# A change to a kernel

A Trainium2 kernel in Tile. Each change is traced through the code before it is run; then its result is given, and at the end why.

## The inputs

From the reference program:

~~~python
D_MODEL = 2048
BATCH = 1
SEQ = 256
DEPTH = 2
N_MIXERS = 2
N_CONV_LAYERS = (DEPTH + N_MIXERS - 1) // N_MIXERS
N_ATTN_LAYERS = DEPTH // N_MIXERS
CONV_WIDTH = 31
DIFF_HEADS = 8
DIFF_HEAD_DIM = D_MODEL // (2 * DIFF_HEADS)
DIFF_V_DIM = 2 * DIFF_HEAD_DIM
D_FF = 4 * D_MODEL
ROPE_THETA = 10000.0
Q_BLOCK = 128
DEEPNORM_ALPHA = (2.0 * DEPTH) ** 0.25
DEEPNORM_BETA = (8.0 * DEPTH) ** -0.25
LN_EPS = 1e-5
RMS_EPS = 1e-5
LAMBDA_PARAM_STD = 0.1
MAX_POS_OFFSET = 1024
kernel_name = "hybrid_conformer_conv_diff_attn_deepnorm_adaln"
~~~

The reference program's inputs, by name, type and shape:

~~~text
x: float32 [1, 256, 2048]
c: float32 [1, 2048]
positions: int32 [1, 256]
ada_w: float32 [2, 2048, 12288]
ada_b: float32 [2, 12288]
ln_mix_g: float32 [2, 2048]
ln_mix_b: float32 [2, 2048]
ln_ffn_g: float32 [2, 2048]
ln_ffn_b: float32 [2, 2048]
conv_pw1_w: float32 [1, 2048, 4096]
conv_pw1_b: float32 [1, 4096]
conv_dw_w: float32 [1, 31, 2048]
conv_dw_b: float32 [1, 2048]
conv_ln_g: float32 [1, 2048]
conv_ln_b: float32 [1, 2048]
conv_pw2_w: float32 [1, 2048, 2048]
conv_pw2_b: float32 [1, 2048]
attn_qkv_w: float32 [1, 2048, 6144]
attn_lq1: float32 [1, 128]
attn_lk1: float32 [1, 128]
attn_lq2: float32 [1, 128]
attn_lk2: float32 [1, 128]
attn_subln_g: float32 [1, 256]
attn_o_w: float32 [1, 2048, 2048]
mlp_w1: float32 [2, 2048, 8192]
mlp_b1: float32 [2, 8192]
mlp_w2: float32 [2, 8192, 2048]
mlp_b2: float32 [2, 2048]
~~~

## The kernel

This version passes the check below. Parts that the changes do not touch are left out, as marked.

~~~python
import math
from contextlib import ExitStack
import numpy as np
import concourse.bass as bass
import concourse.tile as tile
from concourse import mybir
from concourse._compat import with_exitstack
from concourse.masks import make_identity
F32 = mybir.dt.float32
F32R = mybir.dt.float32r
I32 = mybir.dt.int32
AF = mybir.ActivationFunctionType
ALU = mybir.AluOpType
AX = mybir.AxisListType
PSUM = bass.MemoryType.PSUM
P = 128
D = 2048
S = 256
NT = S // P
KC = D // P
DFF = 4 * D
NG = 512
CW = 31
PAD = CW - 1
HD = 128
DEPTH = 2
RES = (0, 1)
ROT = (2, 3)
# ... lines 29 to 35 stand in the diff
AHEAD = 4
POOL_LO = (3,)
U_WAIT = 2
POOL_LEAD = (1,2,3)
POOL_TAIL = (-1,-3)
GF_LOAD = 16
M2 = (196, 207)
M1 = (3,17)
LATE_AT = 7
GF_USE = (2,0,1,1)
ACT_B = (0, 2)
# ... lines 47 to 53 stand in the diff
N_RAW = 4
# ... lines 55 to 60 stand in the diff
LN_EPS = 1e-5
RMS_EPS = 1e-5
LAMBDA_INIT = 0.8 - 0.6 * math.exp(-0.3 * 1)
NEG = -1e30
SH_M, SC_M, G_M, SH_F, SC_F, G_F = range(6)
TWO_PI = 2.0 * math.pi
C1 = 6.28125
C2 = float(np.float32(np.floor((TWO_PI - C1) * 2.0 ** 21) / 2.0 ** 21))
C3 = float(np.float32(TWO_PI - C1 - C2))
MAGIC = 1.5 * 2.0 ** 23
PI_IN = 3.1415925
@with_exitstack
def trunk(
    ctx: ExitStack,
    tc: tile.TileContext,
    x, c, positions, ada_w, ada_b, ln_mix_g, ln_mix_b, ln_ffn_g, ln_ffn_b,
    conv_pw1_w, conv_pw1_b, conv_dw_w, conv_dw_b, conv_ln_g, conv_ln_b,
    conv_pw2_w, conv_pw2_b, attn_qkv_w, attn_lq1, attn_lk1, attn_lq2, attn_lk2,
    attn_subln_g, attn_o_w, mlp_w1, mlp_b1, mlp_w2, mlp_b2, inv_freq, out,
):
    nc = tc.nc
    const = ctx.enter_context(tc.tile_pool(name="const", bufs=1))
    big = ctx.enter_context(tc.tile_pool(name="big", bufs=1))
    wraw = ctx.enter_context(tc.tile_pool(name="wraw", bufs=N_RAW))
    wsp = ctx.enter_context(tc.tile_pool(name="wsp", bufs=N_SP))
    work = ctx.enter_context(tc.tile_pool(name="work", bufs=2))
    small = ctx.enter_context(tc.tile_pool(name="small", bufs=2))
    dram = ctx.enter_context(tc.tile_pool(name="dram", bufs=2, space=bass.MemoryType.DRAM))
    early = ExitStack()
    araw = early.enter_context(tc.tile_pool(name="araw", bufs=2))
    econv = early.enter_context(tc.tile_pool(name="econv", bufs=1))
    late = {}
    ps_mm = ctx.enter_context(tc.tile_pool(name="ps_mm", bufs=4, space=PSUM))
    ps_tp = [early.enter_context(tc.tile_pool(name="ps_tp", bufs=3, space=PSUM))]
    ps_ada = early.enter_context(tc.tile_pool(name="ps_ada", bufs=1, space=PSUM))
    def tp_tile(name):
        return ps_tp[0].tile([P, 512], F32, tag="tp", name=name)
    def mm_bank(name):
        return ps_mm.tile([P, NG], F32, tag="mm", name=name)
    ident = const.tile([P, P], F32, name="ident")
    make_identity(nc, ident)
    ones = const.tile([P, P], F32, name="ones")
    nc.gpsimd.memset(ones, 1.0)
    neg_half = const.tile([P, 1], F32, name="neg_half")
    nc.gpsimd.memset(neg_half, -0.5)
    def inv_sqrt(dst, src, n):
        nc.gpsimd.tensor_tensor(dst, src, neg_half.broadcast_to([P, n]), op=ALU.pow)
    def load_rows(rows_list, name, queue=None):
        rt = work.tile([P, P], F32, tag="S", name=f"rows_{name}", bufs=3)
        o = 0
        for r in rows_list:
            (queue or nc.scalar).dma_start(rt[o:o + r.shape[0], :], r)
            o += r.shape[0]
        return rt[:o, :]
    def as_cols(rt, name):
        n = rt.shape[0]
        pt = tp_tile(f"pt_{name}")
        nc.tensor.transpose(out=pt[:, :n], in_=rt, identity=ident[:n, :n])
# ... lines 119 to 145 stand in the diff
    nc.vector.tensor_tensor(cond, cond, cT, op=ALU.mult)
    condr = const.tile([P, KC, 32], F32, tag="early1", name="condr")
    nc.vector.tensor_copy(condr, cond.unsqueeze(2).broadcast_to([P, KC, 32]))
    z = big.tile([P, NT, D], F32, name="z")
    ticks, put_off, trailing = [0], [], []
    def defer(n, fn):
        put_off.append((ticks[0] + n, fn))
    def tick(n=1):
        ticks[0] += n
        due = [f for d, f in put_off if d <= ticks[0]]
        put_off[:] = [(d, f) for d, f in put_off if d > ticks[0]]
        for f in due:
            f()
        flush()
    def flush():
        while trailing:
            trailing.pop(0)()
    adab = []
    mods = {}
    def mod_tile(i, v):
        return const.tile([P, KC], F32, name=f"mod_{i}_{v}")
    def ada_raw(name, first):
        if first:
            n_raw[0] += 1
            if n_raw[0] % 4 in (3, 0):
                return ux[:, n_raw[0] % 4 // 3 * 2048:(n_raw[0] % 4 // 3 + 1) * 2048]
        return araw.tile([P, 2048], F32, tag="araw", name=name)
    n_raw = [0]
    ux = big.tile([P, 4096], F32, tag="uTh", name="conv_ux")
    def slice_tiles(i, v, f0, nf, first):
        n0, w = (v * KC + f0) * P, nf * P
        per = 2048 // w
        av = ada_w[i].rearrange("(kc p) n -> p kc n", p=P)
        def load(a):
            t = ada_raw(f"aw_{i}_{v}_{f0}_{a}", first)
            tv = t.rearrange("p (j n) -> p j n", n=w)
            nc.sync.dma_start(tv, av[:, per * a:per * (a + 1), n0:n0 + w])
            return tv
        return load, per, w
    def ada_slice_dve_steps(i, v, f0, nf, m, first=True):
        st = {}
        load, per, w = slice_tiles(i, v, f0, nf, first)
        def finish():
            pt = tp_tile(f"apt_{i}_{v}_{f0}")
            for f in range(nf):
                nc.tensor.matmul(pt[:, f:f + 1], lhsT=st["acc"][:, f * P:(f + 1) * P], rhs=ones[:, 0:1],
                                 start=True, stop=True)
            nc.vector.tensor_tensor(m[:, f0:f0 + nf], pt[:, :nf], adab[i][:, v * KC + f0:v * KC + f0 + nf],
                                    op=ALU.add)
            if f0 + nf == KC:
                mods[(i, v)] = m
        def step(a):
            wv = st.pop(a, None)
            if wv is None:
                wv = load(a)
            for kc in range(a * per, (a + 1) * per):
                if kc == 0 and w > NG:
                    pool, tag = ((econv, "acc0") if f0 == 0 else (work, "bc_gb"))
                    st["acc"] = pool.tile([P, 2 * NG], F32, tag=tag, name=f"aacc_{i}_{v}_{f0}", bufs=1)
                elif kc == 0:
                    st["acc"] = work.tile([P, NG], F32, tag="C", name=f"aacc_{i}_{v}_{f0}")[:, :w]
                if kc == 0:
                    nc.vector.tensor_scalar(st["acc"], wv[:, 0, :], cond[:, 0:1], None, ALU.mult)
# ... lines 209 to 211 left out
            if kc == KC - 1 and not first:
                defer(DVE_WAIT, finish)
        steps = [lambda a=a: step(a) for a in range(KC // per)]
        if first:
            return [lambda a=a: st.update({a: load(a)}) for a in range(KC // per)], steps, finish
        return steps
    def ada_slice_steps(i, v, f0, nf, m, first=False, apart=False):
        st = {}
        load, per, w = slice_tiles(i, v, f0, nf, first)
        def finish():
# ... lines 222 to 228 left out
            nc.vector.tensor_tensor(mf, mf, adab[i][:, v * KC + f0:v * KC + f0 + nf], op=ALU.add)
            if f0 + nf == KC:
                mods[(i, v)] = m
        def step(a):
# ... lines 233 to 241 left out
            if kc == KC - 1:
                st["rows"] = work.tile([P, NG], F32, tag="A", name=f"arow_{i}_{v}_{f0}")[:, :w]
                nc.scalar.copy(st["rows"], st["ps"])
                if not first:
                    defer(2, finish)
        steps = [lambda a=a: step(a) for a in range(KC // per)]
        if first:
            return [lambda a=a: st.update({a: load(a)}) for a in range(KC // per)], steps, finish
        if apart:
            return [lambda a=a: st.update({a: load(a)}) for a in range(KC // per)], steps
        return steps
    def ada_steps(i, v, q0=0, m=None):
        st = {}
        c0, nr = q0 * NG, 32 * (4 - q0)
        def step(kc):
            w = wraw.tile([P, 2048], F32, tag="raw", name=f"adaw_{i}_{v}_{kc}")[:, c0:]
# ... lines 258 to 264 left out
            if kc == KC - 1:
                st["m"] = m or mod_tile(i, v)
                def sums():
# ... lines 268 to 273 left out
                    defer(COL_WAIT, lambda: columns(rows))
                def columns(rows):
# ... lines 276 to 279 left out
                    for q in range(q0, 4):
                        nc.vector.tensor_tensor(st["m"][:, 4 * q:4 * q + 4],
                                                pt.rearrange("p (j n) -> p j n", j=4)[:, :, 32 * (q - q0)],
                                                adab[i][:, v * KC + 4 * q:v * KC + 4 * q + 4], op=ALU.add)
                    mods[(i, v)] = st["m"]
                defer(SUM_WAIT, sums)
# ... lines 286 to 308 left out
        assert all(iv in mods for iv in ivs), ivs
    def hT_pair(tag, name):
        hi = big.tile([P, KC, S], F32R, tag=tag + "h", name=name + "_hi")
        lo = big.tile([P, KC, S], F32R, tag=tag + "l", name=name + "_lo")
        return hi, lo
    def put_split(pair, c0, n, s0, ns, src, eng=None, trail=False):
# ... lines 315 to 317 left out
        nc.scalar.copy(h, src)
        def low():
            (eng or nc.vector).tensor_tensor(l, src, h.bitcast(F32), op=ALU.subtract)
        if trail:
            trailing.append(low)
        else:
            low()
    def to_featT(src, pair, mul, add, name, c2s):
        pts = {}
        for c2 in c2s:
            pts[c2] = tp_tile(f"{name}_t{c2}")
            for j in range(2):
                cc = 2 * c2 + j
                for t in range(NT):
                    nc.tensor.transpose(out=pts[c2][:, j * S + t * P: j * S + (t + 1) * P],
                                        in_=src[:, t, cc * P:(cc + 1) * P], identity=ident)
        def rest():
            for c2, pt in pts.items():
                h32 = work.tile([P, 2, S], F32, tag="B", name=f"{name}_h{c2}")
                for j in range(2):
                    cc = 2 * c2 + j
                    if j == 0:
                        nc.vector.tensor_scalar(h32[:, j, :], pt[:, j * S:(j + 1) * S],
                                                mul[:, cc:cc + 1], add[:, cc:cc + 1], ALU.mult, ALU.add)
                    else:
                        nc.scalar.activation(h32[:, j, :], pt[:, j * S:(j + 1) * S], AF.Identity,
                                             scale=mul[:, cc:cc + 1], bias=add[:, cc:cc + 1])
                put_split(pair, 2 * c2, 2, 0, S, h32)
        return rest
    def feat_t(src, pair, mul, add, t, name):
        def block(b):
            pt = tp_tile(f"{name}_t{t}{b}")
            h32 = work.tile([P, 4, P], F32, tag="B", name=f"{name}_h{t}{b}")
            for j in range(4):
                cc = 4 * b + j
                nc.tensor.transpose(out=pt[:, j * P:(j + 1) * P], in_=src[:, t, cc * P:(cc + 1) * P],
# ... lines 354 to 366 left out
    def load_raw(src, name):
        raw = wraw.tile([P, 2048], F32, tag="raw", name=f"w_{name}")[:, :src.shape[1] * NG]
        rv = raw.rearrange("p (a h n) -> p a h n", a=src.shape[1], h=src.shape[2])
        for h in range(src.shape[2]):
            raws["dma"] = nc.sync.dma_start(rv[:, :, h, :], src[:, :, h, :])
        return raw
    def split_raw(raw, name):
        parts = []
        per = 1024 // NG
        for q in range(raw.shape[1] // 1024):
            rq = raw[:, q * 1024:(q + 1) * 1024]
            hi = wsp.tile([P, 1024], F32R, tag="whi", name=f"wh_{name}_{q}")
# ... lines 379 to 385 left out
    def mm_parts(pss, pair, parts, kc0, first, last, ticking=True):
        hi, lo = pair
        for a, (wh, wl) in enumerate(parts):
            kc = kc0 + a
            for t in range(NT):
# ... lines 391 to 394 left out
                nc.tensor.matmul(pss[t], lhsT=xl, rhs=wh, start=False, stop=(kc == last))
            if a % 2 and ticking:
                tick()
    def group(pair, srcs, name, pump):
        pss = [mm_bank(f"{name}_ps{t}") for t in range(NT)]
        nk = sum(s.shape[1] for s in srcs)
        kc = 0
        for i, src in enumerate(srcs):
            parts = split_raw(load_raw(src, f"{name}_{i}"), f"{name}_{i}")
# ... lines 404 to 408 left out
    def add_group(key, pair, srcs, lead=False, tail=False, pump=None, start=None, pre_t=None, on_t=None,
# ... lines 410 to 415 left out
        per = srcs[0].shape[1]
        for blk in blocks:
# ... lines 418 to 420 left out
            jobs.append(dict(key=key, pair=pair, n=2 * len(blk), kc0=blk[0] * per, nk=per * len(srcs),
                             start=start if first else None, pre_t=pre_t if first else None, pre_done=False, prep=prep if first else None, on_t=on_t, bias=bias if first else None,
                             between=between if first else None))
            for i in blk:
                for q in range(2):
                    pool = ((lead and 2 * i + q in POOL_LEAD) or (tail and 2 * (i - len(srcs)) + q in POOL_TAIL)
                            or 2 * i + q in on_pool)
                    halves.append((f"{key}_{i}", srcs[i], q, pump, nc.gpsimd if pool else nc.vector))
    def fetch(n):
        while len(split) < min(n, len(halves)):
            name, src, q, pump, eng = halves[len(split)]
            if q == 0:
                raws["raw"] = wraw.tile([P, 2048], F32, tag="raw", name=f"w_{name}")
                raws["dma"] = nc.sync.dma_start(raws["raw"].rearrange("p (a n) -> p a n", a=src.shape[1]), src)
            rq = raws["raw"][:, q * 1024:(q + 1) * 1024]
            hi = wsp.tile([P, 1024], F32R, tag="whi", name=f"wh_{name}_{q}")
# ... lines 437 to 439 left out
            per = src.shape[1] // 2
            hv = hi.rearrange("p (a n) -> p a n", a=per)
            lv = lo.rearrange("p (a n) -> p a n", a=per)
            split.append([(hv[:, a, :], lv[:, a, :]) for a in range(per)])
            if q == 1 and pump is not None:
                pump()
    def run_jobs():
        banks, h = {}, 0
        for n, job in enumerate(jobs):
# ... lines 449 to 452 left out
            key, nk = job["key"], job["nk"]
            if job["kc0"] == 0:
                banks[key] = [mm_bank(f"{key}_ps{t}") for t in range(NT)]
            pss = banks[key]
            def half(j, t):
                steps = []
                kc0 = job["kc0"] + j * len(split[h])
                for a, (wh, wl) in enumerate(split[h + j]):
                    kc = kc0 + a
                    for tt in t:
# ... lines 463 to 467 left out
                        if kc == 0 and job["bias"] is not None:
                            for n, (sel, row) in enumerate(job["bias"]()):
# ... lines 470 to 474 left out
                        if kc == nk - 1 and job["on_t"] is not None:
                            steps.append(lambda tt=tt: job["on_t"](tt, pss[tt]))
                return steps
            if job["n"] == 2:
                for j in range(2):
# ... lines 480 to 482 left out
                    tick()
            else:
                fetch(h + 4)
                tail = []
                for t in range(NT):
                    if job["between"]:
                        job["between"](GF_USE[2 * t])
                    for j in range(4):
# ... lines 491 to 495 left out
                        if steps and t == 0:
                            tail = steps[0]() or []
                            nxt = jobs[n + 1] if n + 1 < len(jobs) else None
                            if nxt is not None and nxt["prep"] is not None:
                                tail.append(nxt["prep"])
# ... lines 501 to 518 left out
                        if j % 2:
                            tick()
# ... lines 521 to 539 left out
    def normalise(src, t, mv, rs, nb, js=range(4), on_act=False):
        for j in js:
            sl = slice(j * NG, (j + 1) * NG)
            if on_act:
                nc.scalar.activation(src[:, t, sl], src[:, t, sl], AF.Identity, scale=rs, bias=nb)
            else:
                nc.vector.tensor_scalar(src[:, t, sl], src[:, t, sl], mv[:, 0:1], rs, ALU.subtract, ALU.mult)
    def gate_bcast(m, name):
# ... lines 548 to 553 left out
        rows = work.tile([P, P], F32, tag="S", name=f"{name}_r", bufs=3)[:KC, :]
# ... lines 555 to 565 left out
    def base_x(g_row, b_row, name, first, step):
        def quarter(q):
            sl = slice(q * NG, (q + 1) * NG)
            gbr = work.tile([P, 2, NG], F32, tag="bc_gb", name=f"{name}_gb{q}", bufs=1)
            gr = bc_row(g_row[sl], f"{name}_g{q}", gbr[:, 0, :])
            if b_row is not None:
                br = bc_row(b_row[sl], f"{name}_b{q}", gbr[:, 1, :])
                nc.gpsimd.tensor_scalar(br, br, ALPHA, 0.0, ALU.mult, ALU.add)
            for t in range(NT):
                nc.gpsimd.tensor_tensor(z[:, t, sl], z[:, t, sl], gr, op=ALU.mult)
                if b_row is not None:
                    nc.gpsimd.tensor_tensor(z[:, t, sl], z[:, t, sl], br, op=ALU.add)
        for q in range(4):
            defer(first + step * q, lambda q=q: quarter(q))
    def base_bias(gb, b2, name, step, b_row=None):
        def quarter(q):
            sl = slice(q * NG, (q + 1) * NG)
            cst = bc_row(b2[sl], f"{name}_b2{q}")
            if b_row is not None:
                gbr = work.tile([P, 2, NG], F32, tag="bc_gb", name=f"{name}_br{q}", bufs=1)
                br = bc_row(b_row[sl], f"{name}_b{q}", gbr[:, 0, :])
                nc.gpsimd.tensor_scalar(br, br, ALPHA, 0.0, ALU.mult, ALU.add)
            nc.gpsimd.tensor_tensor(cst, cst, gb[:, sl], op=ALU.mult)
            if b_row is not None:
                nc.gpsimd.tensor_tensor(cst, cst, br, op=ALU.add)
            for t in range(NT):
                nc.gpsimd.tensor_tensor(z[:, t, sl], z[:, t, sl], cst, op=ALU.add)
        quarter(0)
        for q in range(1, 4):
            defer(step * q, lambda q=q: quarter(q))
    def add_gated(ps, gb, t, q, name):
        sl = slice(q * NG, (q + 1) * NG)
        tmp = work.tile([P, NG], F32, tag="C", name=name)
        nc.vector.tensor_tensor(tmp, ps, gb[:, sl], op=ALU.mult)
        nc.vector.tensor_tensor(z[:, t, sl], z[:, t, sl], tmp, op=ALU.add)
    def stats_tile(name):
        return [small.tile([P, 4, 6], F32, tag=f"st{t}", name=f"{name}_st{t}") for t in range(NT)]
    def h_scalars(g, b, sc, sh, scale, name):
        mul = small.tile([P, KC], F32, tag="hmul", name=f"{name}_mul", bufs=2)
        add = small.tile([P, KC], F32, tag="hadd", name=f"{name}_add", bufs=2)
        if g is None:
            nc.vector.tensor_scalar(mul, sc, 1.0, None, ALU.add)
            return mul, sh
        s1 = small.tile([P, KC], F32, tag="hs1", name=f"{name}_s1", bufs=2)
        nc.vector.tensor_scalar(s1, sc, 1.0, None, ALU.add)
        nc.vector.scalar_tensor_tensor(mul, g, 1.0 / scale, s1, ALU.mult, ALU.mult)
        nc.vector.tensor_tensor(add, b, s1, op=ALU.mult)
        nc.vector.tensor_tensor(add, add, sh, op=ALU.add)
        return mul, add
    UW = PAD + S + 1
    XW = 2 * UW - 3
    xs_buf = [ux[:, 0:4 * 2 * UW], econv.tile([P, 4 * 2 * UW], F32, name="conv_x")]
    xs_buf = [x_.rearrange("p (b s) -> p b s", b=4) for x_ in xs_buf]
    u_buf = [ux[:, (4 + i) * 2 * UW:(5 + i) * 2 * UW].rearrange("p (n s) -> p n s", n=2) for i in range(3)]
    vst = [small.tile([P, KC, 6], F32, tag=f"vst{t}", name=f"vst{t}", bufs=1) for t in range(NT)]
    pw1v = conv_pw1_w[0].rearrange("(kc p) (h n) -> p kc h n", p=P, h=2)
    def conv_done(ch, dst):
        def finish():
            pt = tp_tile(f"vt_{ch}")
            for t in range(NT):
                nc.tensor.transpose(out=pt[:, t * P:(t + 1) * P], in_=dst[:, t * P:(t + 1) * P],
                                    identity=ident)
            nc.scalar.copy(vtok[:, :, ch * P:(ch + 1) * P],
                           pt[:, :S].rearrange("p (t n) -> p t n", t=NT))
            for t in range(NT):
# ... lines 631 to 641 stand in the diff
                    nc.vector.tensor_copy(dst, src)
    def conv_taps(j):
        cs[j]["dg"] = dg = [[], []]
        for n in range(2):
            for hb in range(2):
                w = work.tile([P, 16, 32], F32, tag="CB"[n], name=f"conv_w_{j}_{n}_{hb}")
                nc.vector.tensor_tensor(
                    w, eye.unsqueeze(1).broadcast_to([P, 16, 32]),
                    wct[:, 2 * j + n, 4 * hb:4 * hb + 4].rearrange("p k b -> p (k b)").unsqueeze(2).broadcast_to([P, 16, 32]),
                    op=ALU.mult)
                dg[n].append(w)
    def conv_products(j, n):
        ch = 2 * j + n
        ps = tp_tile(f"cv_{ch}")
# ... lines 656 to 662 stand in the diff
        conv_done(ch, dst)
    n_conv = [0]
    def pump_conv():
        n_conv[0] += 1
        while 32 - len(dve_q) < ADA_T1 * n_conv[0] / (4 * (8 - len(RES + ROT))):
            pump_early(dve_q)
    def glu_copy(j, pss):
        cs[j]["ut"] = []
        for t in range(NT):
            u_t = work.tile([P, NG], F32, tag="A", name=f"utok_{j}_{t}")
            nc.scalar.copy(u_t, pss[t])
# ... lines 674 to 681 stand in the diff
        pa = tp_tile(f"pa_{j}")
        pg = tp_tile(f"pg_{j}")
        for cc in range(2):
            for t in range(NT):
                o = cc * S + t * P
                nc.tensor.transpose(out=pa[:, o:o + P], in_=ut[t][:, cc * P:(cc + 1) * P], identity=ident)
                nc.tensor.transpose(out=pg[:, o:o + P], in_=ut[t][:, 256 + cc * P:256 + (cc + 1) * P],
                                    identity=ident)
        nc.vector.memset(u[:, :, 0:PAD], 0.0)
        nc.vector.memset(u[:, :, UW - 1:], 0.0)
        for cc in range(2):
            ch = 2 * j + cc
            sg = work.tile([P, S], F32, tag="S", name=f"sg_{j}_{cc}", bufs=3)
            nc.scalar.activation(sg, pg[:, cc * S:(cc + 1) * S], AF.Sigmoid,
                                 bias=cv["pw1b"][:, KC + ch:KC + ch + 1], scale=1.0)
            nc.vector.scalar_tensor_tensor(u[:, cc, PAD:PAD + S], pa[:, cc * S:(cc + 1) * S],
                                           cv["pw1b"][:, ch:ch + 1], sg, ALU.add, ALU.mult)
    hT = hT_pair("hT", "h0")
    mul = small.tile([P, KC], F32, tag="hmul", name="h0_mul")
    m_sc, m_sh = mod_tile(0, SC_M), mod_tile(0, SH_M)
    pss0 = {g: [mm_bank(f"pw1_{g}_ps{t}") for t in range(NT)] for g in RES}
    accs = {g: [vtok[:, t, (ACC0 + r) * NG:(ACC0 + r + 1) * NG] for t in range(NT)] for r, g in enumerate(ROT)}
    wct = const.tile([P, KC, 8, 4], F32, name="wct")
# ... lines 705 to 715 stand in the diff
            nc.tensor.transpose(out=pt[:, j * 4 * CW:(j + 1) * 4 * CW], in_=taps[:, j * P:(j + 1) * P],
                                identity=ident[:4 * CW, :4 * CW])
        ptv = pt[:, :16 * CW].rearrange("p (j k q) -> p j k q", j=4, q=4)
        wcv = wct.rearrange("p (q j) k b -> p j k q b", j=4)
        for b in range(4):
            for r in range(4):
                n4 = (CW - r + 3) // 4
                dst = wcv[32 * r:32 * r + 32, :, :n4, :, b]
                src = ptv[32 * b:32 * b + 32, :, r::4, :]
                if b:
                    nc.scalar.copy(dst, src)
# ... lines 727 to 738 stand in the diff
    first_part = tc.manual_schedule(engines={engines.PE, engines.DVE, engines.Activation, engines.SP})
    first_part.__enter__()
    ada_load, ada_step, ada_end = [], [], []
    for f0, nf in SLICES:
        sc = ada_slice_dve_steps(0, SC_M, f0, nf, m_sc)
        sh = ada_slice_steps(0, SH_M, f0, nf, m_sh, True)
        for a in range(len(sc[0])):
# ... lines 746 to 752 stand in the diff
    def load_w():
        if n_w[0] < len(w_src):
            name, src = w_src[n_w[0]]
            w_raw.append((load_raw(src, name), name))
            n_w[0] += 1
    def split_w():
        if w_raw:
            w_parts.append(split_raw(*w_raw.pop(0)))
            load_w()
    def ada_pair(s):
        sc_step, sh_step = ada_step[s].pop(0)
        sc_step()
        sh_step()
        for _ in range(2):
            if ada_load:
                ada_load.pop(0)()
    def end_ada(s):
        f0, nf = SLICES[s]
        for f in ada_end[s]:
            f()
        nc.vector.tensor_scalar(mul[:, f0:f0 + nf], m_sc[:, f0:f0 + nf], 1.0, None, ALU.add)
        to_featT(z, hT, mul, m_sh, "h0", range(f0 // 2, (f0 + nf) // 2))()
    for _ in range(4):
        ada_load.pop(0)()
    for t in range(NT):
# ... lines 778 to 784 stand in the diff
    end_ada(0)
    for s, (f0, nf) in enumerate(SLICES):
        last = f0 + nf == KC
        nxt = [] if last else ada_step[s + 1]
        for n, g in enumerate(order[s]):
            split_w()
            pss = pss0[g] if g in RES else [tp_tile(f"pw1_{g}_{s}_ps{t}") for t in range(NT)]
            k0, k1 = (0, KC - 1) if g in RES else (f0, f0 + nf - 1)
            parts = w_parts.pop(0)
            if n == len(order[s]) - 1 and not last:
                mm_parts(pss, hT, parts[:nf // 2], f0, k0, k1, False)
                end_ada(s + 1)
                mm_parts(pss, hT, parts[nf // 2:], f0 + nf // 2, k0, k1, False)
            else:
                mm_parts(pss, hT, parts, f0, k0, k1, False)
                for _ in range(2 if n == 0 and len(nxt) > 2 else 1):
                    if nxt:
                        ada_pair(s + 1)
            if g in ROT:
                for t in range(NT):
                    if s == 0:
                        nc.scalar.copy(accs[g][t], pss[t])
                    else:
                        nc.vector.tensor_tensor(accs[g][t], accs[g][t], pss[t], op=ALU.add)
# ... lines 809 to 822 stand in the diff
    gate0 = {}
    def alpha_x(t, q):
        sl = slice(q * NG, (q + 1) * NG)
        nc.scalar.activation(z[:, t, sl], z[:, t, sl], AF.Copy, scale=ALPHA)
    bias0 = {}
    def pw2_bias():
        rows = work.tile([P, NG], F32, tag="bc_b2", name="pw2b", bufs=1)[0:4]
        with tc.issue_after(raws["dma"].ins):
            nc.sync.dma_start(rows, conv_pw2_b[0].rearrange("(q n) -> q n", n=NG))
        hl = work.tile([P, 2, NG], F32R, tag="X", name="pw2b_hl", bufs=3)[0:4]
        nc.scalar.copy(hl[:, 0, :], rows)
        nc.vector.tensor_tensor(hl[:, 1, :], rows, hl[:, 0, :].bitcast(F32), op=ALU.subtract)
        one = small.tile([4, 4], F32R, tag="one4", name="one4", bufs=1)
        nc.scalar.copy(one, ident[0:4, 0:4])
        bias0.update(hl=hl, one=one)
# ... lines 838 to 852 stand in the diff
                    f"pw1_{j}", pump_conv)
        glu_copy(j, pss)
        if j < 7:
            defer(1, lambda j=j: glu(j))
    conv_taps(7)
    glu(7)
    conv_shift(7)
    def fill(n):
        for _ in range(n):
            pump_early(pe_q)
            tick()
    warm = small.tile([P, 1], F32, tag="warm", name="warm", bufs=1)
# ... lines 865 to 876 stand in the diff
    for t in range(NT):
        nc.vector.bn_aggr(mv[:, t, :], vst[t])
    nc.vector.tensor_scalar(rs, mv[:, :, 1], LN_EPS, None, ALU.add)
    inv_sqrt(rs, rs, NT)
    nc.vector.scalar_tensor_tensor(nb, mv[:, :, 0], -1.0, rs, ALU.mult, ALU.mult)
    for q in range(4):
        for t in range(NT):
            normalise(vtok, t, mv[:, t, :], rs[:, t:t + 1], nb[:, t:t + 1], [q], on_act=(t == 1 and q != 3))
    fill(FILL[3])
    oT = hT_pair("hT", "swish")
    def swish(c2):
        pt = tp_tile(f"sw_{c2}")
        y = work.tile([P, 2, S], F32, tag="B", name=f"swy_{c2}")
        for j in range(2):
            cc = 2 * c2 + j
            for t in range(NT):
                nc.tensor.transpose(out=pt[:, j * S + t * P: j * S + (t + 1) * P],
                                    in_=vtok[:, t, cc * P:(cc + 1) * P], identity=ident)
        for j in range(2):
            cc = 2 * c2 + j
            nc.scalar.activation(y[:, j, :], pt[:, j * S:(j + 1) * S], AF.Silu,
                                 scale=cv["clng"][:, cc:cc + 1], bias=cv["clnb"][:, cc:cc + 1])
        put_split(oT, 2 * c2, 2, 0, S, y)
    for c2 in range(3):
        swish(c2)
        if c2 < 2:
            fill(FILL[4])
    for c2 in range(3, 8):
        defer(max(1, c2 - 3), lambda c2=c2: swish(c2))
    def ln_t(st, t, scale, name):
        d = {}
        def stats():
            d["m"] = ln_finish(st[t], scale, f"{name}{t}")
        def norm():
            mv, rs = d["m"]
            nb = ln_shift(mv, rs, f"{name}{t}")
            for j in range(4):
                normalise(z, t, mv, rs, nb, [j], on_act=j in ACT_Q)
        return [stats, norm]
    def out_proj(pair, w2d, gate, name, pump, at_end, start=None, hold=False, on_pool=((),) * 4, bias=None):
        st = stats_tile(name)
        def on_t(q):
            def fn(t, ps):
                add_gated(ps, gate["gb"], t, q, f"{name}_g{q}{t}")
                nc.vector.bn_stats(st[t][:, q, :], z[:, t, q * NG:(q + 1) * NG])
                if q == 3:
                    return at_end(st, t)
            return fn
        def add(q, **kw):
            add_group(f"{name}_{q}", pair, wtiles(w2d, 0, KC, q * NG), tail=(q == 3), pump=pump,
                      start=start if q == 0 else None, on_t=on_t(q), on_pool=on_pool[q],
                      bias=bias and bias(q), **kw)
        for q in range(4):
            if not hold:
                add(q)
            elif q < 2:
                add(q, only=range(3))
        if hold:
            add(0, only=[3])
            add(1, only=[3])
            add(2)
            add(3)
# ... lines 939 to 960 left out
    def mlp(i, ln_g, ln_b, gcol, bcol, pump, at_end, start=None, mid=None):
# ... lines 962 to 983 left out
        def begin_w2(q):
            if q == 0:
                defer(4, start_gate)
        for q in range(4):
            for g in range(4):
                n0 = q * D + g * NG
                def on_t1(t, ps, q=q, g=g, n0=n0):
                    us = work.tile([P, NG], F32, tag="A", name=f"us_{i}_{q}_{g}_{t}")
                    nc.scalar.copy(us, ps)
                    uT = cur["uT"]
                    def rest():
# ... lines 995 to 1000 left out
                        nc.vector.tensor_tensor(r, pt.rearrange("p (a n) -> p a n", a=4),
                                                cv["b1c"][:, f0:f0 + 4].unsqueeze(2).broadcast_to([P, 4, P]), op=ALU.add)
                        nc.vector.scalar_tensor_tensor(r, r, 0.0, r, ALU.max, ALU.mult)
                        put_split(uT, g * 4, 4, t * P, P, r, trail=True)
                    defer(U_WAIT, rest)
# ... lines 1006 to 1020 left out
    def begin_late():
        pump_early(dve_q, 100)
        pump_early(pe_q, 100)
        while not all(iv in mods for iv in [(0, SC_F), (0, SH_F)]):
            tick()
        defer(LATE_AT, close_early)
# ... lines 1027 to 1029 left out
        ps_tp[0] = ctx.enter_context(tc.tile_pool(name="ps_tp2", bufs=4, space=PSUM))
# ... lines 1031 to 1044 left out
    mlp(0, ln_mix_g[0], ln_mix_b[0], cv["lnc"][:, 0:16], cv["lnc"][:, 16:32], pump_slow,
        lambda st, t: ln_t(st, t, ALPHA, "lna"), start=begin_late, mid=lambda: attn_tables())
    at = {}
    def attn_tables():
# ... lines 1049 to 1056 left out
        at.update(cos=rope[:, 0], sinP=rope[:, 1], sinN=rope[:, 2])
        def positions_f():
            nc.vector.tensor_copy(posf, posi)
        def angles(t, which, dst):
            ang = work.tile([P, 64], F32, tag="S", name=f"ang{t}{which}", bufs=3)
            nc.vector.tensor_scalar(ang, ivf, posf[:, t:t + 1], None, ALU.mult)
            kk = work.tile([P, 64], F32, tag="S", name=f"kk{t}_{which}", bufs=3)
# ... lines 1064 to 1066 left out
            rr = work.tile([P, 64], F32, tag="S", name=f"rr{t}_{which}", bufs=3)
# ... lines 1068 to 1073 left out
            nc.scalar.activation(dst[:, t, :], rr, AF.Sin)
        def negative():
            for t in range(NT):
                nc.vector.tensor_scalar(at["sinN"][:, t, :], at["sinP"][:, t, :], -1.0, None, ALU.mult)
        lrow = work.tile([P, 4, HD], F32, tag="bc_gb", name="lrow", bufs=1)[0:1]
        for n, v in enumerate((attn_lq1, attn_lk1, attn_lq2, attn_lk2)):
# ... lines 1080 to 1084 left out
        at["lam"] = const.tile([P, 1], F32, name="lam")
        def lam_sums():
            lpr = work.tile([P, 2, HD], F32, tag="S", name="lpr", bufs=3)[0:1]
# ... lines 1088 to 1093 left out
        def lam_all():
            plam = tp_tile("plam")
            nc.tensor.matmul(plam[:, 0:1], lhsT=ones[0:1, :], rhs=lam1, start=True, stop=True)
            nc.scalar.copy(at["lam"], plam[:, 0:1])
        at["mask"] = const.tile([P, 2 * P], F32, name="mask")
        nc.gpsimd.memset(at["mask"], 0.0)
        nc.gpsimd.affine_select(out=at["mask"], in_=at["mask"], pattern=[[-1, 2 * P]], compare_op=ALU.is_ge,
                                fill=NEG, base=P, channel_multiplier=1)
        steps = [positions_f]
        for t in range(NT):
            steps += [lambda t=t: angles(t, 0.0, at["sinP"]), lambda t=t: angles(t, 0.25, at["cos"])]
        steps += [negative, lam_sums, lam_one, lam_all]
        for n, f in enumerate(steps):
            defer(4 + 3 * n, f)
    sc1 = {}
    def begin_attn():
        sc1["hT"] = hT_pair("hT", "ha")
        sc1["oT"] = hT_pair("uT", "attno")
        base_x(ln_ffn_g[0], ln_ffn_b[0], "basea", 6, 5)
    def prep_attn():
        need((1, SC_M), (1, SH_M))
        sc1["mul"], sc1["add"] = h_scalars(cv["lnc"][:, 32:48], cv["lnc"][:, 48:64], mods[(1, SC_M)], mods[(1, SH_M)],
# ... lines 1116 to 1123 left out
    def rope_evac(nm, g, kv):
        def on_t(t, ps):
            ph = ps.rearrange("p (h d) -> p h d", h=4)
            p1 = work.tile([P, 4, P], F32, tag="A", name=f"rp1_{nm}{g}{t}")
            nc.vector.tensor_tensor(p1.rearrange("p h (b d) -> p (h b) d", b=2),
                                    ps.rearrange("p (h d) -> p h d", d=64),
                                    at["cos"][:, t, :].unsqueeze(1).broadcast_to([P, 8, 64]), op=ALU.mult)
            p2 = work.tile([P, 4, P], F32, tag="B", name=f"rp2_{nm}{g}{t}")
            nc.vector.tensor_tensor(p2[:, :, 0:64], ph[:, :, 64:128],
                                    at["sinN"][:, t, :].unsqueeze(1).broadcast_to([P, 4, 64]), op=ALU.mult)
            nc.vector.tensor_tensor(p2[:, :, 64:128], ph[:, :, 0:64],
                                    at["sinP"][:, t, :].unsqueeze(1).broadcast_to([P, 4, 64]), op=ALU.mult)
            nc.vector.tensor_tensor(p1, p1, p2, op=ALU.add)
            def rest():
# ... lines 1138 to 1140 left out
                if t == 0:
                    kv[nm] = work.tile([P, 4, S], F32, tag="X", name=f"{nm}T_{g}", bufs=3)
                nc.scalar.copy(kv[nm][:, :, t * P:(t + 1) * P], pt.rearrange("p (h n) -> p h n", h=4))
            defer(3, rest)
        return on_t
    def unit(g, hh, qb, kv):
# ... lines 1147 to 1149 left out
        def s1():
# ... lines 1151 to 1157 left out
            sm = work.tile([P, 2, S], F32, tag="C", name=f"{nm}_sm")
            nc.vector.tensor_tensor(
                sm[:, :, :kend], spv[:, :, :kend],
                at["mask"][:, 2 * P - kend:].unsqueeze(1).broadcast_to([P, 2, kend]), op=ALU.add)
# ... lines 1162 to 1169 left out
        def s1b():
# ... lines 1171 to 1173 left out
            nc.vector.tensor_scalar(sm[:, 1, :kend], sm[:, 1, :kend], rz[:, 1:2], at["lam"], ALU.mult, ALU.mult)
            nc.vector.scalar_tensor_tensor(sm[:, 0, :kend], sm[:, 0, :kend], rz[:, 0:1],
                                           sm[:, 1, :kend], ALU.mult, ALU.subtract)
        def s2():
# ... lines 1178 to 1182 left out
            aT = work.tile([P, S], F32, tag="R", name=f"{nm}_aT", bufs=3)
            nc.scalar.copy(aT[:, :kend], ap_[:, :kend])
            d["aT"] = aT
        def s3():
            aT, vs = d["aT"], kv["v"]
            op = tp_tile(f"{nm}_o")
            for kb in range(qb + 1):
                nc.tensor.matmul(op[:, :256], lhsT=aT[:, kb * P:(kb + 1) * P],
                                 rhs=vs[:, kb, hh * 256:(hh + 1) * 256],
                                 start=(kb == 0), stop=(kb == qb))
            on = work.tile([P, 256], F32, tag="S", name=f"{nm}_on", bufs=3)
# ... lines 1194 to 1199 left out
        def s4():
# ... lines 1201 to 1206 left out
            for e in range(2):
                nc.vector.tensor_scalar(o32[:, e, :], po[:, e * P:(e + 1) * P], cv["subg"][:, e:e + 1],
# ... lines 1209 to 1213 left out
    for g in range(4):
# ... lines 1215 to 1221 left out
        def start_units(g=g, kv=kv):
            units = [unit(g, hh, qb, kv) for hh in range(2) for qb in range(NT)]
            for u, stages in enumerate(units):
                for stage, at_ticks in zip(stages, plan[g == 3]):
                    defer(at_ticks[u], stage)
# ... lines 1227 to 1232 left out
    out_proj(lambda: sc1["oT"], attn_o_w[0], gate1, "wo", pump_slow, lambda st, t: ln_t(st, t, ALPHA, "lnm1"),
             start=lambda: defer(2, start_gate1), hold=True)
    fin = {}
    def last_ln(st, t):
        if t == 0:
            fin["gb"] = big.tile([P, 2, D], F32, tag="hTh", name="fin")
            nc.sync.dma_start(fin["gb"][:, 0, :], ln_ffn_g[1].partition_broadcast(P))
            nc.sync.dma_start(fin["gb"][:, 1, :], ln_ffn_b[1].partition_broadcast(P))
# ... lines 1241 to 1261 left out
    mlp(1, ln_mix_g[1], ln_mix_b[1], cv["lnc"][:, 64:80], cv["lnc"][:, 80:96], pump_slow, last_ln)
    run_jobs()
    tick(20)
    early_ve.__exit__(None, None, None)
    early_pe.__exit__(None, None, None)
_INS = ['x', 'c', 'positions', 'ada_w', 'ada_b', 'ln_mix_g', 'ln_mix_b', 'ln_ffn_g', 'ln_ffn_b',
        'conv_pw1_w', 'conv_pw1_b', 'conv_dw_w', 'conv_dw_b', 'conv_ln_g', 'conv_ln_b',
        'conv_pw2_w', 'conv_pw2_b', 'attn_qkv_w', 'attn_lq1', 'attn_lk1', 'attn_lq2', 'attn_lk2',
        'attn_subln_g', 'attn_o_w', 'mlp_w1', 'mlp_b1', 'mlp_w2', 'mlp_b2']
def kernel(**inputs):
# ... lines 1272 to 1278 left out
    for name in _INS + ["inv_freq"]:
        a = np.ascontiguousarray(inputs[name])
        arrays[f"in_{name}_dram"] = a
        args.append(nc.dram_tensor(f"in_{name}_dram", a.shape, mybir.dt.from_np(a.dtype),
                                   kind="ExternalInput").ap())
    args.append(nc.dram_tensor("out_dram", (1, S, D), F32, kind="ExternalOutput").ap())
# ... lines 1285 to 1288 left out
~~~

## The check

Each version is built for the chip and then run in the instruction-level simulator with its race detector on. The run must end, and the outputs must be finite and agree with the reference within bounds. A version can fail by a data race, a semaphore race, a deadlock, NaN or inf, wrong values, a read of memory that it has not written, or a refusal by the build. The simulator fills memory that was never written with NaN and refuses most reads of bytes that still belong to an earlier tile. Tile gives a tile its slot at its first write; tiles of one tag take their slots in the order in which the code first writes them, while other ready work may be reordered; a deadlock over slots is found when the kernel is built.

## Change 1, to the kernel above

~~~diff
--- before.py
+++ after.py
@@ -29,7 +29,7 @@
 ACC0 = 2
 SLICES = ((0, 2), (2, 4), (6, 4), (10, 4), (14, 2))
 ADA_T1 = 24
-FILL = (3,2,2,1,0)
+FILL = (4,2,2,2,1)
 ADA_MLP = 66
 ADA_WO = 8
 ADA_T2 = 16
@@ -47,7 +47,8 @@
 ACT_Q = (0,2)
 END = ((2, 3), (0,), (1,), (3,), (0, 1, 2), ())
 CV_AT = 1
-OV_AT = 2
+OV_AT = 1
+OV_USE = 5
 SUM_WAIT = 4
 COL_WAIT = 1
 POOL_T2 = ((5,),(2,5),(2,5),())
@@ -55,6 +56,7 @@
 N_SP = 4
 SHIFT = ("act", "act", "act", "dve")
 SHIFT_END = ("act", "dve", "act", "dve")
+GLU_AT = (1, 5)
 CONV_AT = (3, 7, 11, 15, 19, 23, 28)
 DVE_WAIT = 3
 ALPHA = (2.0 * DEPTH) ** 0.25
@@ -119,27 +121,21 @@
         ct = const.tile([P, n], F32, name=f"cols_{name}")
         nc.vector.tensor_copy(ct, pt[:, :n])
         return ct
-    def rows_to_cols(rows_list, name, queue=None):
-        return as_cols(load_rows(rows_list, name, queue), name)
     def vec_rows(v):
         return v.rearrange("(n p) -> n p", p=P)
     c_rows = load_rows([vec_rows(c[0])], "c", nc.sync)
     adab0_rows = load_rows([vec_rows(ada_b[0])], "adab0")
-    conv_rows = load_rows([vec_rows(conv_pw1_b[0]), vec_rows(conv_dw_b[0]),
-                           vec_rows(conv_ln_g[0]), vec_rows(conv_ln_b[0])], "conv")
     vtok = big.tile([P, NT, D], F32, tag="uTl", name="vtok")
     taps = vtok[:4 * CW, 0, :NG]
     nc.scalar.dma_start(taps, conv_dw_w[0].rearrange("k (q c) -> (k q) c", q=4))
-    late_rows = {}
-    for n, (name, vs) in enumerate((("adab1", [ada_b[1]]), ("b1", [mlp_b1[0], mlp_b1[1]]), ("subg", [attn_subln_g[0]]),
-                                    ("ln", [ln_mix_g[0], ln_mix_b[0], ln_ffn_g[0], ln_ffn_b[0], ln_mix_g[1],
-                                            ln_mix_b[1]]))):
+    small_rows = {}
+    def load_small(n, name, vs):
         o = 0
         for v in vs:
             r = vec_rows(v)
-            nc.scalar.dma_start(vtok[o:o + r.shape[0], 1, n * P:(n + 1) * P], r)
+            nc.sync.dma_start(vtok[o:o + r.shape[0], 1, n * P:(n + 1) * P], r)
             o += r.shape[0]
-        late_rows[name] = vtok[:o, 1, n * P:(n + 1) * P]
+        small_rows[name] = vtok[:o, 1, n * P:(n + 1) * P]
     cT = as_cols(c_rows, "c")
     cond = const.tile([P, KC], F32, name="cond")
     nc.scalar.activation(cond, cT, AF.Sigmoid)
@@ -631,11 +627,12 @@
                 nc.vector.bn_stats(vst[t][:, ch, :], vtok[:, t, ch * P:(ch + 1) * P])
         defer(1, finish)
     cs = [{} for _ in range(8)]
-    def conv_shift(j):
+    turn = {j: n for n, j in enumerate(ROT + RES + tuple(range(len(RES + ROT), 8)))}
+    def conv_shift(j, bs=range(4)):
         u = cs[j]["u"].rearrange("p n s -> p (n s)")
-        for b in range(4):
+        for b in bs:
             for r in range(4):
-                dst, src = xs_buf[j % 2][32 * r:32 * r + 32, b, :XW], u[32 * b:32 * b + 32, r:r + XW]
+                dst, src = xs_buf[turn[j] % 2][32 * r:32 * r + 32, b, :XW], u[32 * b:32 * b + 32, r:r + XW]
                 if (SHIFT_END if j == 7 else SHIFT)[(r - b) % 4] == "act":
                     nc.scalar.copy(dst, src)
                 else:
@@ -656,7 +653,7 @@
         for k4 in range(8):
             for b in range(4):
                 nc.tensor.matmul(ps[32 * b:32 * b + 32, :S], lhsT=cs[j]["dg"][n][k4 // 4][:, (k4 % 4) * 4 + b, :],
-                                 rhs=xs_buf[j % 2][:, b, n * UW + 4 * k4:n * UW + 4 * k4 + S],
+                                 rhs=xs_buf[turn[j] % 2][:, b, n * UW + 4 * k4:n * UW + 4 * k4 + S],
                                  start=(k4 == 0), stop=(k4 == 7))
         dst = work.tile([P, S], F32, tag="S", name=f"vpe_{ch}", bufs=3)
         nc.scalar.activation(dst, ps[:, :S], AF.Identity, bias=cv["dwb"][:, ch:ch + 1])
@@ -674,8 +671,8 @@
             cs[j]["ut"].append(u_t)
     def glu(j):
         ut = cs[j]["ut"]
-        if j < len(u_buf):
-            u = u_buf[j]
+        if turn[j] < len(u_buf):
+            u = u_buf[turn[j]]
         else:
             u = work.tile([P, 2, UW], F32, tag="X", name=f"u_{j}", bufs=3)
         cs[j]["u"] = u
@@ -705,11 +702,9 @@
     eye = const.tile([P, 32], F32, name="eye")
     cv = {}
     def conv_vectors():
-        convc = as_cols(conv_rows, "conv")
-        pw1b = convc[:, 0:32]
-        dwb = convc[:, 32:48]
-        clng = convc[:, 48:64]
-        clnb = convc[:, 64:80]
+        convc = as_cols(small_rows["conv"], "conv")
+        cv.update(pw1b=convc[:, 0:32], dwb=convc[:, 32:48], clng=convc[:, 48:64], clnb=convc[:, 64:80])
+    def tap_columns():
         nc.gpsimd.memset(wct, 0.0)
         pt = tp_tile("wct_p")
         for j in range(4):
@@ -727,12 +722,11 @@
                 else:
                     nc.vector.tensor_copy(dst, src)
         nc.vector.tensor_reduce(eye, ident.rearrange("p (r c) -> p c r", c=32), axis=AX.X, op=ALU.add)
-        cv.update(pw1b=pw1b, dwb=dwb, clng=clng, clnb=clnb)
     def other_vectors():
-        adab.append(as_cols(late_rows["adab1"], "adab1"))
-        lnc = as_cols(late_rows["ln"], "ln")
-        b1c = as_cols(late_rows["b1"], "b1")
-        subg = as_cols(late_rows["subg"], "subg")
+        adab.append(as_cols(small_rows["adab1"], "adab1"))
+        lnc = as_cols(small_rows["ln"], "ln")
+        b1c = as_cols(small_rows["b1"], "b1")
+        subg = as_cols(small_rows["subg"], "subg")
         nc.vector.tensor_scalar(subg, subg, 1.0 - LAMBDA_INIT, None, ALU.mult)
         cv.update(lnc=lnc, b1c=b1c, subg=subg)
     engines = mybir.EngineType
@@ -746,7 +740,7 @@
             ada_load.extend([sc[0][a], sh[0][a]])
         ada_step.append([(sc[1][a], sh[1][a]) for a in range(len(sc[0]))])
         ada_end.append((sc[2], sh[2]))
-    order = [tuple(g for gs in zip(ROT, RES) for g in gs)] * (len(SLICES) - 1) + [RES + ROT]
+    order = [tuple(g for gs in zip(ROT, RES) for g in gs)] * (len(SLICES) - 1) + [ROT + RES]
     w_src = [(f"pw1_{g}_{s}", pw1v[:, f0:f0 + nf, :, g * 256:(g + 1) * 256])
              for s, (f0, nf) in enumerate(SLICES) for g in order[s]]
     w_raw, w_parts, n_w = [], [], [0]
@@ -778,7 +772,9 @@
         nc.sync.dma_start(z[:, t, :], x[0, t * P:(t + 1) * P, :])
     for _ in range(N_RAW):
         load_w()
+    load_small(0, "conv", [conv_pw1_b[0], conv_dw_b[0], conv_ln_g[0], conv_ln_b[0]])
     adab.append(as_cols(adab0_rows, "adab0"))
+    tap_columns()
     while ada_step[0]:
         ada_pair(0)
     split_w()
@@ -809,14 +805,17 @@
                 cs[g]["ut"] = accs[g]
             elif last:
                 glu_copy(g, pss)
-            if last and n in (1, 2):
-                glu(RES[n - 1])
-                conv_shift(RES[n - 1])
+            if last and n >= len(ROT):
+                glu(order[s][n - 2])
         if s == CV_AT:
             conv_vectors()
         if s == OV_AT:
-            other_vectors()
-    conv_taps(RES[0])
+            load_small(1, "adab1", [ada_b[1]])
+            load_small(2, "b1", [mlp_b1[0], mlp_b1[1]])
+        if s == OV_AT + 1:
+            load_small(3, "ln", [ln_mix_g[0], ln_mix_b[0], ln_ffn_g[0], ln_ffn_b[0], ln_mix_g[1], ln_mix_b[1]])
+            load_small(0, "subg", [attn_subln_g[0]])
+    conv_taps(ROT[0])
     first_part.__exit__(None, None, None)
     early_pe = tc.manual_schedule(engines={engines.PE})
     early_pe.__enter__()
@@ -838,15 +837,19 @@
     for n in range(8):
         defer(10 + 2 * n, lambda n=n: alpha_x(n % 2, n // 2))
     n_first = len(RES + ROT)
-    for j, at in enumerate(CONV_AT):
-        if j in ROT:
-            defer(at - 9, lambda j=j: glu(j))
-        if j >= len(RES):
-            defer(at - 5 if j < 6 else at - 2, lambda j=j: conv_shift(j))
+    pairs = sorted(turn, key=turn.get)
+    conv_shift(pairs[0])
+    for n in range(2, n_first):
+        defer(GLU_AT[n - 2], lambda j=pairs[n]: glu(j))
+    defer(OV_USE, other_vectors)
+    for n, at in enumerate(CONV_AT):
+        j = pairs[n]
+        for b in range(4 if n else 0):
+            defer(max(1, at - 5) + b if n < 6 else at - 2 + b // 2, lambda j=j, b=b: conv_shift(j, [b]))
         defer(at, lambda j=j: conv_products(j, 0))
         defer(at + 2, lambda j=j: conv_products(j, 1))
-        if j + 1 < len(CONV_AT):
-            defer(at + 2, lambda j=j: conv_taps(j + 1))
+        if n + 1 < len(CONV_AT):
+            defer(at + 2, lambda j=j, n=n: conv_taps(pairs[n + 1]))
     defer(29, pw2_bias)
     for j in range(n_first, 8):
         pss = group(hT, [pw1v[:, i:i + 4, :, j * 256:(j + 1) * 256] for i in range(0, KC, 4)],
@@ -865,12 +868,12 @@
     nc.scalar.activation(warm, ones[:, 0:1], AF.Silu)
     fill(FILL[0])
     conv_products(7, 0)
+    conv_products(7, 1)
     fill(FILL[1])
-    conv_products(7, 1)
     need((0, G_M))
     gate0["gb"] = gate_bcast(mods[(0, G_M)], "gb0")
+    tick(10)
     fill(FILL[2])
-    tick(10)
     mv = small.tile([P, NT, 2], F32, tag="cmv", name="cln_mv", bufs=1)
     rs = small.tile([P, NT], F32, tag="crs", name="cln_rs", bufs=1)
     nb = small.tile([P, NT], F32, tag="cnb", name="cln_nb", bufs=1)
~~~

### Trace

1. The diff in order.
 - Constants: `FILL` changes, `OV_AT` 2→1, `OV_USE = 5` and `GLU_AT = (1, 5)` are new.
 - Row loads: `rows_to_cols`, `conv_rows` and `late_rows` go. `load_small` puts rows in `vtok[:, 1, n*128:]` on the sync queue, under `small_rows`.
 - `turn` and `conv_shift(j, bs)`: xs_buf is picked by `turn[j] % 2`, in the copies and in the products.
 - `glu`: `u_buf[turn[j]]`.
 - `conv_vectors` is split from `tap_columns`; `other_vectors` reads `small_rows`.
 - `order` of the last slice: RES+ROT becomes ROT+RES.
 - Slice loop: glu at n = 2, 3 for ROT; the shifts leave the loop; `load_small` is called at s = 1 and 2; `conv_taps(ROT[0])`.
 - After first_part: `conv_shift(pairs[0])`, two glus deferred by `GLU_AT`, `other_vectors` at tick 5, shifts in quarters, products in `pairs` order.
 - Tail: `conv_products(7, 1)` before a fill, `tick(10)` before `fill(FILL[2])`.

2. Turn order. `ROT + RES + (4..7)` is 2,3,0,1,4,5,6,7, so turn[2]=0, turn[3]=1, turn[0]=2, turn[1]=3, and 4..7 keep their own number. xs_buf alternates 0,1,0,1,0,1,0,1 along `pairs`. u_buf serves turns 0, 1, 2, which are pairs 2, 3, 0; pair 1 takes a tag "X" tile. UW = 287, so xs_buf[0] ends at column 2296 of ux and the third u_buf at 2296 + 3*574 = 4018, below 4096. Copies and products use the same index, so the renumbering is consistent.

3. Row names. "conv" is loaded before the slices and read by `conv_vectors` at s = `CV_AT` = 1. It has 32+16+16+16 = 80 rows. "adab1" (96 rows) and "b1" (128 by its two 64-row parts) are loaded at s = 1, "ln" (6*16 = 96) and "subg" at s = 2. "subg" reuses columns 0:128 after the "conv" transpose has been traced, a write after read on one tile that Tile orders. `other_vectors` at tick 5 reads all four names, each written earlier in program order.

4. Do the rows survive until tick 5? They sit in `vtok[:, 1, 0:512]`. The accs lie at columns 1024..2047. The first conv results are pair 2, chunks 4 and 5, columns 512..767, from tick 4. Pair 0, which would write columns 0..255, has its products at tick 11. No overwrite precedes the read.

5. `tap_columns` reads `taps` in `vtok[:124, 0, :512]`, loaded near the top, and writes `wct` after its memset. `conv_taps(2)` needs `wct` and `eye`, both written there. `cv["pw1b"]`, first read by glu at the last slice, exists since s = 1. Closed by `cv.update(pw1b=...` in `conv_vectors`.

6. Last slice by hand, s = 4, order (2,3,0,1).
 - n = 0, g = 2: two "tp" banks, added to accs; `cs[2]["ut"] = accs[2]`.
 - n = 1, g = 3: likewise.
 - n = 2, g = 0: `glu_copy(0)` writes `utok_0_0` and `utok_0_1`, then `glu(2)`.
 - n = 3, g = 1: `glu_copy(1)` writes `utok_1_0` and `utok_1_1`, then `glu(3)`.
 `glu(0)` and `glu(1)` now come at ticks 1 and 5, after first_part.

7. Slots of tag "A". `u_t = work.tile([P, NG], F32, tag="A", ...)` names no bufs and the pool is `name="work", bufs=2`, so there are two slots. `glu_copy(0)` fills both. Can `glu_copy(1)` get one? Only when `utok_0_0` is released, after its last reader. Its readers are the transposes in `glu(0)`, `in_=ut[t][...]`, into both `pa_0` and `pg_0`. So the ACT copy `nc.scalar.copy(u_t, pss[t])` for g = 1 waits for PE to finish `glu(0)` reads of `ut[0]`.

8. Was that wait harmless before? Yes: there `glu_copy(1)` was followed at once by `glu(0)`, whose transposes needed nothing behind the waiting copy on ACT, so PE could free the slots. The question is what now lies between.

9. ACT order. first_part is `tc.manual_schedule(engines={PE, DVE, Activation, SP})`, so by its name ACT keeps written order there: copy of `utok_0_*`, sigmoids of `glu(2)`, copies of `utok_1_*`, sigmoids of `glu(3)`. The `glu(3)` sigmoids stand behind the waiting copies; the queue is strict FIFO on ScalarE, as the Trainium skill's PSUM page states.

10. PE order and tag "tp". `ps_tp` has `bufs=3`, one tag. PE does `glu(3)`'s transposes into `pa_3` and `pg_3`, two of the three slots. Next in PE order are the matmuls of `group` for j = 4; its first tick comes after two kc, and there `glu(0)` is traced. `pa_0` takes the third slot. The very next transpose writes `pg_0`, which needs a fourth.

11. Who frees `pa_3` or `pg_3`? `pg_3` is read by both `AF.Sigmoid` activations of `glu(3)`. `pa_3` is read by the `scalar_tensor_tensor` that takes `sg`, the output of those sigmoids. Both are therefore held until the `glu(3)` sigmoids run. `pa_0` cannot be freed either, since its own `glu(0)` consumers need `pg_0`.

12. The ring: `pg_0`'s first write waits for a tp slot; that slot waits for `glu(3)`'s sigmoids; these stand behind `glu_copy(1)` on ACT; `glu_copy(1)` waits for a tag "A" slot; that slot waits for the `pg_0` transposes of `ut[0]`. Does an earlier tp tile leave spare room? `pa_2` and `pg_2` free normally, as `glu(2)`'s sigmoids precede `glu_copy(1)`. With everything else freed there are still only three slots for `pa_3, pg_3, pa_0, pg_0`. Could the mm banks save it? Group 4's banks come from `glu_copy(0)`'s release of the g = 0 banks, so PE does reach `glu(0)`; that only brings it to the ring.

13. Is any freedom left? PE is manual again under `early_pe`, and tiles of one tag are first written in code order, so `pg_0` cannot pass `pg_3` nor `utok_1` pass `utok_0`. ACT is free after first_part, but the two relevant groups are both inside it. Tile's automatic semaphores do not change slot counts.

14. Remaining places. Shift quarters for turn 1 fall at ticks 2..5 and its products at 7; turn 2's shifts at 6..9 rewrite xs_buf[0] after pair 2's products at 3 and 5; turn 6's shifts fall at 26 and 27 before 28. `conv_taps` of the next pair follows both products of the current one. Values would come out right if the schedule could be formed.

15. Forecast. The slot ring over tags "A" and "tp" is independent of timing and is met while the schedule is formed, ahead of any value. No other fault was found. The one reservation is that `manual_schedule` is read as keeping written order on ACT. A deadlock at build is expected.

Verdict before the run: it deadlocks (chance of passing: 8 in 100).

### Result

The version deadlocked.

~~~text
DeadlockException: Deadlock detected!
Tile u_6_2516 (needed by I-2527, InstMemset from kernel.py::687) is waiting for a slot of tag 'X' of pool 'work' (bufs=3); all of that tag's slots are held by u_1_1423, u_4_1700, u_5_2116.
Tile utok_1_0_1187 (needed by I-1188, InstTensorCopy from kernel.py::670) is waiting for a slot of tag 'A' of pool 'work' (bufs=2); all of that tag's slots are held by utok_0_0_1153, utok_0_1_1155.
Tile pg_0_1271 (needed by I-1273, InstMatmult from kernel.py::685) is waiting for a slot of tag 'tp' of pool 'ps_tp' (bufs=3); all of that tag's slots are held by pa_0_1270, pa_3_1191, pg_3_1192.
Tile wh_pw1_4_2_1_1399 (needed by I-1401, InstTensorCopy from kernel.py::376) is waiting for a slot of tag 'whi' of pool 'wsp' (bufs=4); all of that tag's slots are held by wh_pw1_4_0_1_1245, wh_pw1_4_1_0_1307, wh_pw1_4_1_1_1311, wh_pw1_4_2_0_1395.
Tile w_pw1_5_2_1842 (needed by I-1843, InstDMACopy from kernel.py::367) is waiting for a slot of tag 'raw' of pool 'wraw' (bufs=4); all of that tag's slots are held by w_pw1_4_2_1392, w_pw1_4_3_1528, w_pw1_5_0_1622, w_pw1_5_1_1742.
Tile aacc_0_4_0_2264 (needed by I-2265, InstTensorScalarPtr from kernel.py::204) is waiting for a slot of tag 'acc0' of pool 'econv' (bufs=1); all of that tag's slots are held by aacc_0_2_0_1251.
Tile aw_0_4_0_2_2453 (needed by I-2454, InstDMACopy from kernel.py::178) is waiting for a slot of tag 'araw' of pool 'araw' (bufs=2); all of that tag's slots are held by aw_0_4_0_0_2262, aw_0_4_0_1_2356.
If the tiles on a line above must be live at the same time, raise bufs= for their tag or give some of them another tag.
  line 1288, in kernel: with tile.TileContext(nc, schedule_with_timeline_sim=True) as tc:
~~~

## Trying a fix

Steps 7 to 12 found it: `utok_1_0` lacks a tag "A" slot (2, held by `utok_0_0`, `utok_0_1`) and `pg_0` a "tp" slot (3, held by `pa_0`, `pa_3`, `pg_3`). `glu(3)` must precede `glu_copy(1)` on ACT; earlier calls cost no extra slots.

~~~diff
--- before.py
+++ after.py
@@ -806,6 +806,6 @@
             elif last:
                 glu_copy(g, pss)
-            if last and n >= len(ROT):
-                glu(order[s][n - 2])
+            if last and n in (1, 2):
+                glu(ROT[n - 1])
         if s == CV_AT:
             conv_vectors()
~~~

At n = 1 `glu(2)` and at n = 2 `glu(3)` find their accs complete. Both sets of sigmoids now precede the copies of `utok_1`, so `pa_3` and `pg_3` free, `pg_0` gets a slot, and `glu(0)` then releases tag "A". At n = 1 pair 3's two matmul banks share "tp" with `pa_2` and `pg_2`, but their adds come earlier on DVE. Another fault hidden in the deferred quarters is the remaining risk; a pass is likely. Chance of passing: 84 in 100.

The patched version passed the check.

The run confirms that the ring is gone and that values agree with the reference; the patched version was not run on a chip. The patch cures the fault. It gives up pair 0's matmuls between pair 3's and the transposes of `glu(2)`, and pair 1's ahead of those of `glu(3)`.

"must precede" is too strong: `glu(0)`, written between `glu_copy(1)` and `glu(3)`, would also break the ring.

## Why change 1 failed

The deciding rule is slot counting with code-order first writes: on an engine that keeps written order, what frees a slot may not stand behind an instruction whose own wait leads back to that slot. It comes from the code and the message; that ACT keeps written order inside `manual_schedule` shows in the message, where `pg_3`, read only by `glu(3)`'s sigmoids, is still held while the copy into `utok_1_0` waits.

The old kernel called `glu(RES[n - 1])` at n = 1, so `glu(0)` came directly after `glu_copy(1)`, with no sigmoid that it needed behind the copy.

On a chip. The build stops while the instructions are being ordered, so no program exists and nothing reaches a chip.

The trace in hindsight. The forecast was right, and by the true cause: steps 7, 9, 10, 11 and 12 hold and decide the case.

Step 9 rested on a reading of `manual_schedule` by its name, and step 10's tick count on the body of `group`, partly left out. The message's holders settle both well enough for this case. Step 14's view that the values come out right agrees with the patched version, which keeps those lines.

To carry over. When a producer such as `glu_copy` and a consumer such as `glu` are reordered or deferred across a section with fixed engine order, list per tag the tiles still held at each first write. Check that whatever frees them does not stand, on such an engine, behind an instruction that waits for a slot, of any tag, whose release needs them freed.
